# A change to a kernel

A Trainium2 kernel in raw Bass. Each change is traced through the code before it is run; then its result is given, and at the end why.

## The inputs

From the reference program:

~~~python
D_MODEL = 2048
BATCH = 1
SEQ = 256
DEPTH = 1
N_MEM = 256
MEM_HEADS = 4
MEM_HD = 256
BRANCH_WIDTH = 1024
MEM_WIDTH = MEM_HEADS * MEM_HD
HG_HEADS = 8
HG_DK = 128
HG_DV = 128
HG_WIDTH = HG_HEADS * HG_DK
HG_CHUNK = 64
MLA_HEADS = 8
MLA_Q_RANK = 512
MLA_KV_RANK = 512
MLA_NOPE = 128
MLA_ROPE = 64
MLA_V = 128
MLA_QK = MLA_NOPE + MLA_ROPE
MLA_WIDTH = MLA_HEADS * MLA_V
ROPE_THETA = 10000.0
Q_BLOCK = 128
N_BRANCH = 3
D_FF = -(-8 * D_MODEL // (3 * 256)) * 256
ALPHA = (2.0 * DEPTH) ** 0.25
BETA = (8.0 * DEPTH) ** -0.25
LN_EPS = 1e-5
RMS_EPS = 1e-6
IN_SPLITS = (HG_WIDTH, HG_WIDTH, HG_WIDTH, HG_WIDTH, HG_WIDTH,
             MLA_Q_RANK, MLA_KV_RANK, MLA_ROPE, MEM_WIDTH, N_BRANCH * D_MODEL)
IN_WIDTH = sum(IN_SPLITS)
kernel_name = "hybrid_hgrn2_mla_memory_deepnorm_encoder"
_drawn_inputs = setup_inputs
def setup_inputs(seed: int = 0) -> dict:
    key = jax.random.key(seed)
    ks = jax.random.split(key, 24)
    f32 = jnp.float32
    L = DEPTH
    def nrm(k, shape, scale):
        return jax.random.normal(k, shape, f32) * scale
    def gain(k, shape):
        return 1.0 + 0.02 * jax.random.normal(k, shape, f32)
    return {
        "x": nrm(ks[0], (BATCH, SEQ, D_MODEL), 1.0),
        "mem": nrm(ks[1], (BATCH, N_MEM, D_MODEL), 1.0),
        "positions": jnp.tile(jnp.arange(SEQ, dtype=jnp.int32)[None, :], (BATCH, 1)),
        "ln_emb_g": gain(ks[2], (D_MODEL,)),
        "ln_emb_b": nrm(ks[3], (D_MODEL,), 0.02),
        "hgrn_lb_logits": nrm(ks[4], (2, DEPTH + 1, HG_WIDTH), 0.5),
        "w_in": nrm(ks[5], (L, D_MODEL, IN_WIDTH), D_MODEL ** -0.5),
        "hgrn_norm_g": gain(ks[6], (L, HG_DV)),
        "mla_g_cq": gain(ks[7], (L, MLA_Q_RANK)),
        "mla_g_ckv": gain(ks[8], (L, MLA_KV_RANK)),
        "mla_w_uq": nrm(ks[9], (L, MLA_Q_RANK, MLA_HEADS * MLA_QK), MLA_Q_RANK ** -0.5),
        "mla_w_ukv": nrm(ks[10], (L, MLA_KV_RANK, MLA_HEADS * (MLA_NOPE + MLA_V)), MLA_KV_RANK ** -0.5),
        "mem_w_kv": nrm(ks[11], (L, D_MODEL, 2 * MEM_WIDTH), D_MODEL ** -0.5),
        "w_branch": nrm(ks[12], (L, N_BRANCH, BRANCH_WIDTH, D_MODEL), BETA * BRANCH_WIDTH ** -0.5),
        "w_o": nrm(ks[13], (L, D_MODEL, D_MODEL), BETA * D_MODEL ** -0.5),
        "ln1_g": gain(ks[14], (L, D_MODEL)),
        "ln1_b": nrm(ks[15], (L, D_MODEL), 0.02),
        "w_ffn_gate": nrm(ks[16], (L, D_MODEL, D_FF), D_MODEL ** -0.5),
        "w_ffn_up": nrm(ks[17], (L, D_MODEL, D_FF), D_MODEL ** -0.5),
        "w_ffn_down": nrm(ks[18], (L, D_FF, D_MODEL), BETA * D_FF ** -0.5),
        "ln2_g": gain(ks[19], (L, D_MODEL)),
        "ln2_b": nrm(ks[20], (L, D_MODEL), 0.02),
    }
def setup_inputs(seed=0):
    import zlib
    import numpy as np
    out = dict(_drawn_inputs(seed))
    spreads = {}
    factors = {'mem': 3.369,
     'ln_emb_b': 2.709,
     'hgrn_lb_logits': 8.0,
     'hgrn_norm_g': 177.424,
     'mla_g_cq': 8.0,
     'mla_g_ckv': 8.0,
     'mla_w_uq': 3.732,
     'mla_w_ukv': 3.011,
     'mem_w_kv': 3.171,
     'ln1_g': 2.673,
     'ln2_g': 24.731,
     'ln2_b': 24.382,
     'ln1_b': 6.073}
    for name, (base, spread) in spreads.items():
        noise = np.random.default_rng([zlib.crc32(name.encode()), seed]).standard_normal(out[name].shape)
        drawn = base * np.exp(spread * noise) if base else spread * noise
        out[name] = __import__('jax').numpy.asarray(drawn.astype(out[name].dtype))
    for name, factor in factors.items():
        out[name] = (out[name] * factor).astype(out[name].dtype)
    return out
~~~

## The kernel

This version passes the check below. Parts that the changes do not touch are left out, as marked.

~~~python
from contextlib import ExitStack
import numpy as np
import concourse.bass as bass
from concourse import mybir
F32 = mybir.dt.float32
F32R = mybir.dt.float32r
I32 = mybir.dt.int32
ALU = mybir.AluOpType
ACT = mybir.ActivationFunctionType
AX_X = mybir.AxisListType.X
P = 128
D = 2048
T = 256
TT = T // P
KD = D // P
BW = 1024
NB = BW // P
RANK = 512
KR = RANK // P
HEADS = 8
NOPE, ROPE, VD = 128, 64, 128
HALF = ROPE // 2
MEM_HEADS, MEM_HD = 4, 256
DFF = 5632
KF = DFF // P
PIECE = 2048
ALPHA = 2.0 ** 0.25
LN_EPS, RMS_EPS = 1e-5, 1e-6
# ... lines 29 to 31 left out
LEVELS = 8
# ... lines 33 to 40 stand in the diff
for _name, _count in PHASES:
    FIRST[_name] = PIECES
# ... lines 43 to 46 left out
GROUP = {}
_g = 0
for _name, _count in PHASES:
# ... lines 50 to 60 stand in the diff
        self.c, self.i, self.step = c, i, step
    def __add__(self, k):
        return Nth(self.c + k, self.i, self.step)
    def at(self, m):
        assert self.step % m == 0
        return self.c % m
    def over(self, m):
        assert self.step % m == 0
        return self.c // m if self.i is None else self.i * (self.step // m) + self.c // m
    def value(self):
        return self.over(1)
def hg_count(pair, step):
    return 11 * pair + (step if step < 10 else 10)
def encoder_program(nc, stream, mem_t, x, pos, ln_rows, lb_logits, hg_gain, c_gains, inv_freq, identity, level_masks,
# ... lines 75 to 78 left out
    base = -(-nc.sbuf_base // 128) * 128
# ... lines 80 to 87 stand in the diff
    ident = at("ident", 96, [P])
# ... lines 89 to 94 left out
    f_fw = at("f_fw", 104, [HEADS, T])
    f_bw = at("f_bw", 112, [HEADS, T])
    q_hg = at("q_hg", 120, [HEADS, T])
# ... lines 98 to 111 left out
    g_hg = at("g_hg", 128, [HEADS, T])
    q_mem = at("q_mem", 120, [NB, T])
# ... lines 114 to 118 left out
    c_raw = at("c_raw", 180, [2 * KR, T])
    k_rope = at("k_rope", 180, [4, 2, T])
# ... lines 121 to 124 left out
    ym_lo = at("ym_lo", 204, [NB, T], F32R)
# ... lines 126 to 132 stand in the diff
    mem_raw = at("mem_raw", 164, [KD, T])
    mem_hi = at("mem_hi", 180, [KD, T], F32R)
    mem_lo = at("mem_lo", 196, [KD, T], F32R)
    h_tok = at("h_tok", 104, [TT, D])
    ln0_rows = at("ln0_rows", 120, [2, D])
    gate = at("gate", 176, [2, 3, 512])
# ... lines 139 to 146 left out
    def cols(a, b):
        return small[:, a:b]
# ... lines 149 to 152 left out
    hgain = cols(80, 81)
    invf = cols(81, 82)
    cgain = cols(84, 84 + 2 * KR)
    head_rows = cols(92, 96)
    mv = small[:, 96:100].rearrange("p (t k) -> p t k", t=2)
# ... lines 158 to 163 stand in the diff
        side = [ctx.enter_context(nc.psum_tensor(f"side{i}", [P, 512], F32)) for i in range(4)]
        def sem(name):
            return ctx.enter_context(nc.semaphore(name))
        raw_full = [sem(f"raw_full{i}") for i in range(4)]
        h_ready = sem("h_ready")
        l_ready = sem("l_ready")
        piece_used = sem("piece_used")
        pair_free = [sem(f"pair_free{i}") for i in range(2)]
        act_step = sem("act_step")
# ... lines 173 to 179 stand in the diff
        ones_set = sem("ones_set")
        mem_h = sem("mem_h")
        mem_l = sem("mem_l")
# ... lines 183 to 195 left out
        c_squared = sem("c_squared")
        c_summed = sem("c_summed")
        c_var = sem("c_var")
        c_root = sem("c_root")
        c_scaled = sem("c_scaled")
        c_hi_done = sem("c_hi_done")
        c_lo_done = sem("c_lo_done")
        q_rotated = sem("q_rotated")
        k_rotated = sem("k_rotated")
        kz_done = sem("kz_done")
# ... lines 206 to 212 left out
        hg_gated = sem("hg_gated")
# ... lines 214 to 219 stand in the diff
        exped = sem("exped")
# ... lines 221 to 226 left out
        gate_full = [sem(f"gate_full{i}") for i in range(2)]
        merged_sum = sem("merged_sum")
        merged_h = sem("merged_h")
        merged_l = sem("merged_l")
# ... lines 231 to 234 left out
        ff_l = sem("ff_l")
# ... lines 236 to 241 left out
        def wait_taken(eng, g):
            g = g if isinstance(g, Nth) else Nth(g)
            eng.wait_ge(pair_free[g.at(2)], (Nth(g.over(2)) if g.i is None else Nth(g.c // 2, g.i, g.step // 2)).value() + 1)
        def hg_at(n, later):
            k = n - later - HG_SLOT
            return divmod(k, HG_STEPS) if 0 <= k < HG_STEPS * PAIRS else None
        @block.sync
# ... lines 249 to 255 stand in the diff
                rounds = (b - a) // 4
                if rounds > 1:
                    with sp.Fori(0, rounds) as i:
                        for j in range(4):
                            load(Nth(a + j, i, 4))
# ... lines 261 to 271 stand in the diff
                sp.dma_start(ln0_rows[:, r, :], ln_rows[r:r + 1, :].to_broadcast([P, D])).then_inc(rows_in, 16)
            load(Nth(2))
            sp.dma_start(ident[:], identity).then_inc(const_in, 16)
            sp.dma_start(masks[:], level_masks).then_inc(const_in, 16)
            sp.dma_start(small[:, 0:32], lb_logits).then_inc(const_in, 16)
# ... lines 277 to 284 left out
            for t in range(TT):
                sp.dma_start(h_scratch[t * P:(t + 1) * P, :], h_tok[:, t, :]).then_inc(h_saved, 16)
            loads(20, HG_END + 1)
            sp.wait_ge(hg_mult, hg_count(PAIRS - 1, 9) + 1)
            for w in range(4):
# ... lines 290 to 296 stand in the diff
            sp.dma_start(k_mem[:].rearrange("p (u b) t -> p u (b t)", b=2),
                         scratch[U_KM:U_KM + 4].rearrange("u p c -> p u c")).then_inc(mem_back, 16)
# ... lines 299 to 305 stand in the diff
                        load(Nth(first + 3 * cg + b, i, 12))
                        if b == 1:
                            if cg == 0:
                                sp.wait_ge(valued, UNITS_ATTN)
                                for w in range(4):
                                    sp.wait_ge(spilled[w], 16 * (UNITS // 4))
                            wait_taken(sp, Nth(GROUP["branch"] + 3 * (cg - 2) + 2, i, 12))
                            sp.dma_start(gate[:, cg % 2, :, :],
                                         scratch[bass.ds(i * 12 + (U_GATES + 3 * cg), 3)]
                                         .rearrange("u p c -> p u c")).then_inc(gate_full[cg % 2], 16)
            first = FIRST["w_o"]
# ... lines 317 to 327 left out
            for t in range(TT):
                sp.wait_ge(out_rows, t + 1)
                sp.dma_start(out[t * P:(t + 1) * P, :], z[:, t, :]).then_inc(out_done, 16)
            sp.wait_ge(out_done, 16 * TT)
        @block.gpsimd
        def _(pool):
            pool.memset(ones[:], 1.0).then_inc(ones_set, 1)
# ... lines 335 to 341 stand in the diff
                if s == 11:
                    pool.wait_ge(hg_taken, hg_count(p, 9) + 1)
                    o = q_hg[:, 2 * p:2 * p + 2, :]
                    pool.tensor_tensor(dst, o, o, ALU.mult).then_inc(hg_packed_k, 1)
# ... lines 346 to 353 left out
                for hand, src in ((0, pre_c), (1, pre_d)):
                    last = pool.tensor_copy(
# ... lines 356 to 373 stand in the diff
        @block.scalar
        def _(act):
            steps = [0]
            def chain(ins):
                steps[0] += 1
                ins.then_inc(act_step, 1)
# ... lines 380 to 391 stand in the diff
                    if w >= 4:
                        act.wait_ge(spilled[w % 4], 16 * (w // 4))
                    if token_major:
                        src = pair[g % 2][:, j, :]
                        dst = spill[:, w % 4, :]
# ... lines 397 to 403 stand in the diff
                    else:
                        chain(ins)
                    act.dma_start(scratch[w], spill[:, w % 4, :]).then_inc(spilled[w % 4], 16)
# ... lines 407 to 422 stand in the diff
                if n == 3:
# ... lines 424 to 429 left out
                if LN_SLOT < n <= LN_SLOT + 8:
                    b = n - 1 - LN_SLOT
                    act.wait_ge(turned, b + 1)
# ... lines 433 to 446 stand in the diff
                    if 2 <= j <= 8 and j % 2 == 0:
                        if name == "f_fw" and j == 2:
# ... lines 449 to 452 left out
                if j in (4, 8):
                    c = j // 4 - 1
                    take(n, GROUP["i_hg"] + c, v_hg[:, :, c * 512:(c + 1) * 512], ACT.Copy, 512)
                j = n - FIRST["c_q"]
# ... lines 457 to 466 stand in the diff
                for name, dst in (("uq_nope", q_nope), ("uk", k_nope)):
                    j = n - FIRST[name]
                    if 1 <= j <= 2:
                        for b in range(2):
                            take(n, GROUP[name] + 2 * (j - 1) + b, dst[:, 4 * (j - 1) + 2 * b:4 * (j - 1) + 2 * b + 2, :],
                                 ACT.Copy)
                if n == FIRST["uq_rope"] + 1:
                    act.wait_ge(c_lo_done, 1)
                    for b in range(2):
                        take(n, GROUP["uq_rope"] + b, rope_x[:, b, :, :], ACT.Copy)
                j = n - FIRST["uv"]
                if 1 <= j <= 2:
                    take(n, GROUP["uv"] + j - 1, v_mla[:, :, (j - 1) * 512:j * 512], ACT.Copy, 512)
# ... lines 480 to 490 stand in the diff
                    k = hg_count(p, s)
# ... lines 492 to 503 left out
                now = hg_at(n, 3)
# ... lines 505 to 511 stand in the diff
            def attention(n):
# ... lines 513 to 531 left out
                if u is not None:
# ... lines 533 to 535 left out
                    else:
                        b = 2 * (u - HEADS)
                        act.activation(yc_hi[:, b:b + 2, :], side[3][:].rearrange("p (k t) -> p k t", k=2), ACT.Copy)\
                           .then_inc(y_h, 1)
# ... lines 540 to 551 stand in the diff
                                           merged[:, cg % 2, :].rearrange("p (b t) -> p b t", b=2), ACT.Copy)\
                               .then_inc(merged_h, 1)
# ... lines 554 to 560 stand in the diff
            norm_root(2)
            for b in range(8):
                act.wait_ge(turned, 8 + b + 1)
                t, k = b // 4, 4 * (b % 4)
# ... lines 565 to 573 stand in the diff
                        wait_taken(act, Nth(g - 1, i, 2))
                        act.activation(silu[:].rearrange("p (b t) -> p b t", b=2), pair[g % 2][:, :, 0:T], ACT.Silu)\
                           .then_inc(pair_free[g % 2], 1)
                    if j == 3:
                        wait_taken(act, Nth(g + 1, i, 2))
# ... lines 579 to 585 stand in the diff
        def _(dve):
            steps = [0]
            def chain(ins):
                steps[0] += 1
                ins.then_inc(dve_step, 1)
# ... lines 591 to 607 stand in the diff
                chain(last)
                chain(dve.bn_aggr(mv[:, t, :], stats[:, t, :, :].rearrange("p c k -> p (c k)")))
            def want_root():
                dve.tensor_scalar(rstd, mv[:, :, 1], LN_EPS, None, ALU.add).then_inc(var_ready, 1)
# ... lines 612 to 658 left out
            def hg_make(p, s):
# ... lines 660 to 693 left out
                if s < 8:
                    at_ = 2 * T - 4 * T // (2 * w)
                    for tot, f in ((tot_fw, f_fw), (tot_bw, f_bw)):
                        pairs = totals(tot, f)
                        flat = tot[:].rearrange("p h t -> p (h t)")
# ... lines 699 to 705 stand in the diff
# ... lines 706 to 729 left out
            def attention(n):
# ... lines 731 to 746 left out
                if u is not None:
# ... lines 748 to 751 left out
                    else:
                        b = 2 * (u - HEADS)
                        dve.tensor_tensor(yc_lo[:, b:b + 2, :], side[3][:].rearrange("p (k t) -> p k t", k=2),
                                          yc_hi[:, b:b + 2, :].bitcast(F32), ALU.subtract).then_inc(y_l, 1)
            def slot(n):
                if n == 1:
                    for t in range(TT):
# ... lines 759 to 765 stand in the diff
# ... lines 766 to 772 left out
                for d, (name, f) in enumerate((("f_fw", f_fw), ("f_bw", f_bw))):
                    j = n - FIRST[name]
                    if 2 <= j <= 8 and j % 2 == 0:
                        wait_taken(dve, GROUP[name] + j // 2 - 1)
                        for h in (j - 2, j - 1):
                            last = dve.tensor_scalar(f[:, h, :], f[:, h, :], lb_rest[:, d, h:h + 1], lb[:, d, h:h + 1],
# ... lines 779 to 794 stand in the diff
                        dve.wait_ge(c_hi_done, j + 1)
                        dve.tensor_tensor(c_lo[:, s, :], c_raw[:, s, :], c_hi[:, s, :].bitcast(F32), ALU.subtract)\
                           .then_inc(c_lo_done, 1)
# ... lines 798 to 818 left out
# ... lines 819 to 846 stand in the diff
                        free = pair_free[group.at(2)]
                        if b == 0:
                            dve.tensor_tensor(acc, src, by, ALU.mult).then_inc(free, 1)
# ... lines 850 to 873 left out
            def want_root_of_sums(last):
                chain(last)
                for t in range(TT):
                    ins = dve.bn_aggr(mv[:, t, :], stats[:, t, :, :].rearrange("p c k -> p (c k)"))
                chain(ins)
# ... lines 879 to 885 stand in the diff
# ... lines 886 to 891 left out
            n = FIRST["ffn"]
# ... lines 893 to 899 stand in the diff
                        dve.tensor_tensor(ff[:].rearrange("p (b t) -> p b t", b=2), pair[(g0 + 1) % 2][:, :, 0:T],
                                          silu[:].rearrange("p (b t) -> p b t", b=2), ALU.mult).then_inc(pair_free[(g0 + 1) % 2], 1)
                        dve.wait_ge(ff_h, i + 1)
                        dst = bass.ds(i * 2, 2)
                        dve.tensor_tensor(ff_lo[:, dst, :], ff[:].rearrange("p (b t) -> p b t", b=2),
                                          ff_hi[:, dst, :].bitcast(F32), ALU.subtract).then_inc(ff_l, 1)
# ... lines 906 to 913 stand in the diff
# ... lines 914 to 918 left out
        def _(pe):
            def begin(n):
                pe.wait_ge(l_ready, n.value() + 1)
            def begin_group(g):
                g = g if isinstance(g, Nth) else Nth(g)
# ... lines 924 to 931 stand in the diff
                    pe.matmul(out, w_hi[:, k, f], hi[:, a, :], start=first and k == 0, stop=False)
                    pe.matmul(out, w_hi[:, k, f], lo[:, a, :], start=False, stop=False)
# ... lines 934 to 941 stand in the diff
# ... lines 942 to 947 left out
            def f_piece(n, g, half, hi, lo, halves=2):
                begin(n)
                if half == 0:
                    begin_group(g)
                for b in range(2):
                    mm = features(n, pair[g.at(2)][:, b, 0:T], 256, b * P, 8, 8 * half, hi, lo, half == 0,
                                  half == halves - 1)
                mm.then_inc(piece_used, 1)
# ... lines 956 to 966 left out
            def turn(b, src, k0, rows):
# ... lines 968 to 971 left out
                for j in range(4):
# ... lines 973 to 979 stand in the diff
# ... lines 980 to 1050 left out
            def after(n):
# ... lines 1052 to 1058 stand in the diff
                        for b in range(KR):
                            mm = pe.matmul(side[2][:, 0:T], ones[:], c_sq[:, b, :], start=b == 0, stop=b == KR - 1)
                        mm.then_inc(c_summed, 1)
                now = hg_at(n, 1)
                if now:
                    hg_multiply(*now)
                attention(n)
# ... lines 1066 to 1090 stand in the diff
                    n = FIRST[name] + j
# ... lines 1092 to 1099 left out
            for r in range(2):
                n = Nth(FIRST["k_rope"] + r)
                begin(n)
# ... lines 1103 to 1108 stand in the diff
            with pe.Fori(0, 2) as i:
# ... lines 1110 to 1116 stand in the diff
            pe.wait_ge(turned_l, 16)
# ... lines 1118 to 1124 stand in the diff
    w_mem, w_branch, w_o = inputs["mem_w_kv"][0], inputs["w_branch"][0], inputs["w_o"][0]
    w_gate, w_up, w_down = inputs["w_ffn_gate"][0], inputs["w_ffn_up"][0], inputs["w_ffn_down"][0]
    at, begin = 0, {}
    for name, width in (("q", BW), ("i", BW), ("f_fw", BW), ("f_bw", BW), ("g", BW), ("c_q", RANK), ("c_kv", RANK),
                        ("k_rope", ROPE), ("q_mem", BW), ("gates", 3 * D)):
        begin[name] = at
# ... lines 1131 to 1135 left out
    def features(w, c0, width):
        for c in range(c0, c0 + width, 256):
            for half in range(2):
                yield cut(w, 8 * half, 8, slice(c, c + 256))
    def tokens(w, c0, width, quarters=4):
# ... lines 1141 to 1146 left out
    rope = uq + NOPE + np.arange(HALF)
# ... lines 1148 to 1158 stand in the diff
    for part in (0, NOPE):
        for four in range(2):
# ... lines 1161 to 1166 stand in the diff
    for c in range(0, D, 256):
# ... lines 1168 to 1210 left out
~~~

## The check

Each version is built for the chip and then run in the instruction-level simulator with its race detector on. The run must end, and the outputs must be finite and agree with the reference within bounds. A version can fail by a data race, a semaphore race, a deadlock, NaN or inf, wrong values, a read of memory that it has not written, or a refusal by the build. The simulator fills memory that was never written with NaN and refuses most reads of bytes that still belong to an earlier tile.

## Change 1, to the kernel above

~~~diff
--- before.py
+++ after.py
@@ -33,8 +33,8 @@
 PI_A, PI_B = 6.28125, 0.0019350051879882812
 PI_C = 2 * np.pi - PI_A - PI_B
 ROUND = 12582912.0
-PHASES = [("mem_k", 8), ("mem_v", 8), ("q_mem", 8), ("g_hg", 8), ("f_fw", 8), ("f_bw", 8), ("q_hg", 8), ("i_hg", 8),
-          ("c_q", 4), ("c_kv", 4), ("uq_nope", 2), ("uq_rope", 1), ("uk", 2), ("uv", 2), ("k_rope", 2),
+PHASES = [("mem_k", 8), ("mem_v", 8), ("c_q", 4), ("c_kv", 4), ("f_fw", 8), ("f_bw", 8), ("q_hg", 8), ("i_hg", 8),
+          ("uq_nope", 2), ("uq_rope", 1), ("uk", 2), ("uv", 2), ("k_rope", 2), ("q_mem", 8), ("g_hg", 8),
           ("gates", 48), ("branch", 24), ("w_o", 16), ("ffn", 88), ("down", 44)]
 FIRST = {}
 PIECES = 0
@@ -50,11 +50,13 @@
     GROUP[_name] = _g
     _g += GROUPS[_name]
 U_KM, U_VM, U_QM, U_G, U_GATES = 0, 4, 8, 12, 16
+LOOK = 2
 UNITS = U_GATES + 24
 LN_SLOT = 5
-HG_SLOT, HG_STEPS, PAIRS = 57, 12, 4
+HG_SLOT, HG_STEPS, PAIRS = FIRST["i_hg"] + 1, 13, 4
 HG_END = HG_SLOT + HG_STEPS * PAIRS + 3
-ATTN_SLOTS = [84 + 3 * u for u in range(HEADS)] + [114 + 3 * u for u in range(MEM_HEADS)]
+ATTN_SLOTS = [FIRST["q_mem"] + 4 + 4 * u for u in range(HEADS)] + [HG_END + 10 + 3 * u for u in range(MEM_HEADS)]
+assert ATTN_SLOTS[-1] + 4 < FIRST["branch"]
 UNITS_ATTN = len(ATTN_SLOTS)
 class Nth:
     def __init__(self, c, i=None, step=0):
@@ -80,8 +82,8 @@
     def at(name, kb, shape, dt=F32):
         return nc.alloc_sbuf_tensor_at(name, [P] + shape, dt, offset=base + int(kb * KB))
     raw = at("raw", 0, [4, PIECE])
-    weight_hi = at("weight_hi", 32, [2, PIECE], F32R)
-    weight_lo = at("weight_lo", 48, [2, PIECE], F32R)
+    weight_lo = at("weight_lo", 0, [4, PIECE], F32R)
+    weight_hi = at("weight_hi", 32, [4, PIECE], F32R)
     act_hi = at("act_hi", 64, [KD, T], F32R)
     act_lo = at("act_lo", 80, [KD, T], F32R)
     ln2_rows = at("ln2_rows", 64, [2, D])
@@ -126,7 +128,8 @@
     yc_hi = at("yc_hi", 160, [NB, T], F32R)
     yc_lo = at("yc_lo", 168, [NB, T], F32R)
     spill = at("spill", 212, [4, 512])
-    c_sq = at("c_sq", 212, [KR, T])
+    c_sq = at("c_sq", 136, [KR, T])
+    c_rs = at("c_rs", 140, [T])
     rope_x = at("rope_x", 212, [2, 2, T])
     rope_t = at("rope_t", 216, [2, 2, T])
     prob = at("prob", 220, [2, T])
@@ -158,6 +161,7 @@
     rstd = cols(100, 102)
     row_max = cols(104, 106)
     row_sum = cols(106, 108)
+    spare = cols(108, 109)
     stats = small[:, 128:176].rearrange("p (t c k) -> p t c k", t=2, c=4)
     with ExitStack() as ctx:
         pair = [ctx.enter_context(nc.psum_tensor(f"pair{i}", [P, 2, 512], F32)) for i in range(2)]
@@ -173,7 +177,7 @@
         dve_step = sem("dve_step")
         pool_step = sem("pool_step")
         spilled = [sem(f"spilled{i}") for i in range(4)]
-        mem_in = [sem(f"mem_in{i}") for i in range(2)]
+        mem_in = [sem(f"mem_in{i}") for i in range(8)]
         x_in = [sem(f"x_in{i}") for i in range(2)]
         rows_in = sem("rows_in")
         const_in = sem("const_in")
@@ -214,6 +218,8 @@
         yh_h = sem("yh_h")
         yh_l = sem("yh_l")
         g_back = sem("g_back")
+        g_open = sem("g_open")
+        gates_open = sem("gates_open")
         mem_back = sem("mem_back")
         scored = sem("scored")
         maxed = sem("maxed")
@@ -249,7 +255,7 @@
         def _(sp):
             def load(n):
                 if n.c >= 4:
-                    sp.wait_ge(l_ready, (n + -3).value())
+                    sp.wait_ge(piece_used, (n + -3).value())
                 src = stream[n.c] if n.i is None else stream[bass.ds(n.value(), 1)].rearrange("o p c -> p (o c)")
                 sp.dma_start(raw[:, n.at(4), :], src).then_inc(raw_full[n.at(4)], 16)
             def loads(a, b):
@@ -261,11 +267,13 @@
                     a += 4 * rounds
                 for n in range(a, b):
                     load(Nth(n))
-            half = KD // 2
-            sp.dma_start(mem_raw[:, 0:half, :], mem_t[:, 0:half, :]).then_inc(mem_in[0], 16)
-            load(Nth(0))
-            sp.dma_start(mem_raw[:, half:KD, :], mem_t[:, half:KD, :]).then_inc(mem_in[1], 16)
-            load(Nth(1))
+            for c in range(8):
+                two = slice(2 * c, 2 * c + 2)
+                sp.dma_start(mem_raw[:, two, :], mem_t[:, two, :]).then_inc(mem_in[c], 16)
+                if c == 0:
+                    load(Nth(0))
+                if c == 3:
+                    load(Nth(1))
             for t in range(TT):
                 sp.dma_start(h_tok[:, t, :], x[t * P:(t + 1) * P, :]).then_inc(x_in[t], 16)
             for r in range(2):
@@ -290,7 +298,7 @@
                 sp.wait_ge(spilled[w], 16 * (U_G // 4 + 1))
             sp.dma_start(g_hg[:].rearrange("p (u b) t -> p u (b t)", b=2),
                          scratch[U_G:U_G + 4].rearrange("u p c -> p u c")).then_inc(g_back, 16)
-            loads(HG_END + 1, HG_END + 7)
+            loads(HG_END + 1, HG_END + 8)
             sp.wait_ge(yh_l, 1)
             sp.dma_start(q_mem[:].rearrange("p (u b) t -> p u (b t)", b=2),
                          scratch[U_QM:U_QM + 4].rearrange("u p c -> p u c")).then_inc(mem_back, 16)
@@ -299,7 +307,7 @@
             sp.dma_start(v_mem[:].rearrange("p j t c -> p (j t) c"),
                          scratch[U_VM:U_VM + 4].rearrange("u p c -> p u c")).then_inc(mem_back, 16)
             first = FIRST["branch"]
-            loads(HG_END + 7, first)
+            loads(HG_END + 8, first)
             with sp.Fori(0, 2) as i:
                 for cg in range(4):
                     for b in range(3):
@@ -335,7 +343,7 @@
             def hg_pack_k(p, s):
                 k = hg_count(p, s)
                 dst = k_hat[:, k % 2]
-                if s == 10:
+                if s in (10, 12):
                     return
                 if k >= 2:
                     pool.wait_ge(hg_mult, k - 1)
@@ -356,18 +364,14 @@
                         dst.rearrange("p h (b e c) -> p (h b) e c", e=2, c=w)[:, :, hand, :],
                         src[:].rearrange("p h (b e c) -> p (h b) e c", e=2, c=w)[:, :, hand, :])
                 last.then_inc(hg_packed_k, 1)
+            for j in range(2):
+                for g in range(2):
+                    wait_taken(pool, GROUP["c_q"] + 2 * j + g)
+                if j:
+                    pool.wait_ge(c_summed, j)
+                c = c_raw[:, KR * j:KR * (j + 1), :]
+                pool.tensor_tensor(c_sq[:], c, c, ALU.mult).then_inc(c_squared, 1)
             for n in range(HG_SLOT, HG_END + 1):
-                if n == 68 or n == 72:
-                    j = (n - 68) // 4
-                    for g in range(2):
-                        wait_taken(pool, GROUP["c_q"] + 2 * j + g)
-                    if j == 0:
-                        for w in range(4):
-                            pool.wait_ge(spilled[w], 16 * (U_GATES // 4))
-                    else:
-                        pool.wait_ge(c_summed, j)
-                    c = c_raw[:, KR * j:KR * (j + 1), :]
-                    pool.tensor_tensor(c_sq[:], c, c, ALU.mult).then_inc(c_squared, 1)
                 now = hg_at(n, 0)
                 if now:
                     hg_pack_k(*now)
@@ -380,12 +384,10 @@
                 act.wait_ge(act_step, steps[0])
             def split_hi(n):
                 act.wait_ge(raw_full[n.at(4)], (Nth(n.c // 4, n.i, n.step // 4).value() + 1) * 16)
-                if n.c >= 2:
-                    act.wait_ge(piece_used, (n + -1).value())
-                act.activation(weight_hi[:, n.at(2), :], raw[:, n.at(4), :], ACT.Copy).then_inc(h_ready, 1)
+                act.activation(weight_hi[:, n.at(4), :], raw[:, n.at(4), :], ACT.Copy).then_inc(h_ready, 1)
             def ended(n):
                 act.wait_ge(piece_used, n.value() if isinstance(n, Nth) else n)
-            def spill_group(n, g, unit, func, token_major=False):
+            def spill_group(n, g, unit, token_major=False):
                 ended(n)
                 for j in range(2 if token_major else 1):
                     w = unit + j
@@ -397,7 +399,7 @@
                     else:
                         src = pair[g % 2][:, :, 0:T]
                         dst = spill[:, w % 4, :].rearrange("p (b t) -> p b t", b=2)
-                    ins = act.activation(dst, src, func)
+                    ins = act.activation(dst, src, ACT.Copy)
                     if j == (1 if token_major else 0):
                         ins.then_inc(pair_free[g % 2], 1)
                         wait_taken(act, g)
@@ -407,16 +409,16 @@
             def take(n, g, dst, func, columns=T):
                 ended(n)
                 act.activation(dst, pair[g % 2][:, :, 0:columns], func).then_inc(pair_free[g % 2], 1)
-            half = KD // 2
-            for c in range(2):
+            for c in range(8):
+                two = slice(2 * c, 2 * c + 2)
                 act.wait_ge(mem_in[c], 16)
-                act.activation(mem_hi[:, c * half:(c + 1) * half, :], mem_raw[:, c * half:(c + 1) * half, :], ACT.Copy)\
-                   .then_inc(mem_h, 1)
+                act.activation(mem_hi[:, two, :], mem_raw[:, two, :], ACT.Copy).then_inc(mem_h, 1)
                 if c == 0:
                     split_hi(Nth(0))
             split_hi(Nth(1))
+            split_hi(Nth(2))
             def slot(n):
-                split_hi(Nth(n + 1))
+                split_hi(Nth(n + LOOK))
                 if n == 1:
                     act.wait_ge(var_ready, 1)
                     act.activation(rstd, rstd, ACT.Sqrt).then_inc(root_ready, 1)
@@ -433,14 +435,16 @@
                     t, k = b // 4, 4 * (b % 4)
                     act.activation(act_hi[:, k:k + 4, t * P:(t + 1) * P],
                                    side[b % 4][:].rearrange("p (k t) -> p k t", k=4), ACT.Copy).then_inc(turned_h, 1)
-                for name, unit, func in (("mem_k", U_KM, ACT.Copy), ("q_mem", U_QM, ACT.Copy),
-                                         ("g_hg", U_G, ACT.Sigmoid)):
+                for name, unit, count in (("mem_k", U_KM, 8), ("q_mem", U_QM, 8), ("g_hg", U_G, 8),
+                                          ("gates", U_GATES, 48)):
                     j = n - FIRST[name]
-                    if 2 <= j <= 8 and j % 2 == 0:
-                        spill_group(n, GROUP[name] + j // 2 - 1, unit + j // 2 - 1, func)
+                    if 2 <= j <= count and j % 2 == 0:
+                        if name == "q_mem" and j == 2:
+                            act.wait_ge(kz_done, 1)
+                        spill_group(n, GROUP[name] + j // 2 - 1, unit + j // 2 - 1)
                 j = n - FIRST["mem_v"]
                 if j in (4, 8):
-                    spill_group(n, GROUP["mem_v"] + j // 4 - 1, U_VM + 2 * (j // 4 - 1), ACT.Copy, True)
+                    spill_group(n, GROUP["mem_v"] + j // 4 - 1, U_VM + 2 * (j // 4 - 1), True)
                 for name, dst, func in (("f_fw", f_fw, ACT.Sigmoid), ("f_bw", f_bw, ACT.Sigmoid),
                                         ("q_hg", q_hg, ACT.Silu)):
                     j = n - FIRST[name]
@@ -457,10 +461,10 @@
                 if 2 <= j <= 8 and j % 2 == 0:
                     take(n, GROUP["c_q"] + j // 2 - 1, c_raw[:, j - 2:j, :], ACT.Copy)
                 for j in range(2):
-                    if n == 69 + 4 * j:
+                    if n == FIRST["c_q"] + 5 + 4 * j:
                         act.wait_ge(c_var, j + 1)
-                        act.activation(rope_t[:, 1, 0, :], rope_t[:, 1, 0, :], ACT.Sqrt).then_inc(c_root, 1)
-                    if n == 70 + 4 * j:
+                        act.activation(c_rs[:], c_rs[:], ACT.Sqrt).then_inc(c_root, 1)
+                    if n == FIRST["c_q"] + 6 + 4 * j:
                         act.wait_ge(c_scaled, j + 1)
                         act.activation(c_hi[:, KR * j:KR * (j + 1), :], c_raw[:, KR * j:KR * (j + 1), :], ACT.Copy)\
                            .then_inc(c_hi_done, 1)
@@ -480,11 +484,6 @@
                 if n == FIRST["k_rope"] + 2:
                     act.wait_ge(q_rotated, 1)
                     take(n, GROUP["k_rope"], rope_x[:, 0, :, :], ACT.Copy)
-                j = n - FIRST["gates"]
-                if 2 <= j <= 48 and j % 2 == 0:
-                    if j == 2:
-                        act.wait_ge(kz_done, 1)
-                    spill_group(n, GROUP["gates"] + j // 2 - 1, U_GATES + j // 2 - 1, ACT.Sigmoid)
                 now = hg_at(n, 0)
                 if now and now[1] <= 8:
                     p, s = now
@@ -505,7 +504,10 @@
                 if now and now[1] == 11:
                     act.wait_ge(hg_taken, hg_count(*now) + 1)
                     act.activation(hg_rs[:], hg_rs[:], ACT.Sqrt).then_inc(hg_root, 1)
-                if n == HG_END + 3:
+                if n == HG_END + 2:
+                    act.wait_ge(g_back, 16)
+                    act.activation(g_hg[:], g_hg[:], ACT.Sigmoid).then_inc(g_open, 1)
+                if n == HG_END + 4:
                     act.wait_ge(hg_gated, 1)
                     act.activation(yh_hi[:], q_hg[:], ACT.Copy).then_inc(yh_h, 1)
                 attention(n)
@@ -540,12 +542,15 @@
             for n in range(1, FIRST["branch"]):
                 slot(n)
             n = FIRST["branch"]
-            split_hi(Nth(n + 1))
-            spill_group(n, GROUP["gates"] + 23, UNITS - 1, ACT.Sigmoid)
+            split_hi(Nth(n + LOOK))
+            spill_group(n, GROUP["gates"] + 23, UNITS - 1)
             with act.Fori(0, 2) as i:
                 for cg in range(4):
                     for b in range(3):
-                        split_hi(Nth(n + 2 + 3 * cg + b, i, 12))
+                        split_hi(Nth(n + 1 + LOOK + 3 * cg + b, i, 12))
+                        if b == 0:
+                            act.wait_ge(gate_full[cg % 2], (i * 2 + (cg // 2 + 1)) * 16)
+                            act.activation(gate[:, cg % 2], gate[:, cg % 2], ACT.Sigmoid).then_inc(gates_open, 1)
                         if b == 2:
                             act.wait_ge(merged_sum, i * 4 + (cg + 1))
                             act.activation(act_hi[:, bass.ds(i * 8 + 2 * cg, 2), :],
@@ -554,7 +559,7 @@
             n = FIRST["w_o"]
             with act.Fori(0, 4) as i:
                 for j in range(4):
-                    split_hi(Nth(n + 2 + j, i, 4))
+                    split_hi(Nth(n + 1 + LOOK + j, i, 4))
             def norm_root(k):
                 act.wait_ge(var_ready, k)
                 act.activation(rstd, rstd, ACT.Sqrt).then_inc(root_ready, 1)
@@ -565,9 +570,10 @@
                 act.activation(act_hi[:, k:k + 4, t * P:(t + 1) * P],
                                side[b % 4][:].rearrange("p (k t) -> p k t", k=4), ACT.Copy).then_inc(turned_h, 1)
             n = FIRST["ffn"]
+            act.activation(spare, spare, ACT.Silu)
             with act.Fori(0, 22) as i:
                 for j in range(4):
-                    split_hi(Nth(n + 2 + j, i, 4))
+                    split_hi(Nth(n + 1 + LOOK + j, i, 4))
                     if j == 1:
                         g = GROUP["ffn"]
                         ended(Nth(n + 2, i, 4))
@@ -579,7 +585,7 @@
                         act.activation(ff_hi[:, bass.ds(i * 2, 2), :], ff[:].rearrange("p (b t) -> p b t", b=2),
                                        ACT.Copy).then_inc(ff_h, 1)
             n = FIRST["down"]
-            for m in range(n + 2, PIECES):
+            for m in range(n + 1 + LOOK, PIECES):
                 split_hi(Nth(m))
             norm_root(3)
         @block.vector
@@ -591,17 +597,17 @@
                 dve.wait_ge(dve_step, steps[0])
             def split_lo(n):
                 dve.wait_ge(h_ready, (n + 1).value())
-                dve.tensor_tensor(weight_lo[:, n.at(2), :], raw[:, n.at(4), :], weight_hi[:, n.at(2), :].bitcast(F32),
+                dve.tensor_tensor(weight_lo[:, n.at(4), :], raw[:, n.at(4), :], weight_hi[:, n.at(4), :].bitcast(F32),
                                   ALU.subtract).then_inc(l_ready, 1)
-            half = KD // 2
-            for c in range(2):
+            for c in range(8):
                 dve.wait_ge(mem_h, c + 1)
-                s = slice(c * half, (c + 1) * half)
-                dve.tensor_tensor(mem_lo[:, s, :], mem_raw[:, s, :], mem_hi[:, s, :].bitcast(F32), ALU.subtract)\
+                two = slice(2 * c, 2 * c + 2)
+                dve.tensor_tensor(mem_lo[:, two, :], mem_raw[:, two, :], mem_hi[:, two, :].bitcast(F32), ALU.subtract)\
                    .then_inc(mem_l, 1)
                 if c == 0:
                     split_lo(Nth(0))
             split_lo(Nth(1))
+            split_lo(Nth(2))
             def row_stats(t, src):
                 for c in range(4):
                     last = dve.bn_stats(stats[:, t, c, :], src[:, t, c * 512:(c + 1) * 512])
@@ -699,7 +705,7 @@
                         last = dve.tensor_tensor(flat[:, at_:at_ + 2 * n], pairs[:, :, 0], pairs[:, :, 1], ALU.mult)
                 last.then_inc(hg_made, 1)
             def hg_take(p, s):
-                if s == 10:
+                if s in (10, 12):
                     return
                 k = hg_count(p, s)
                 bank = side[k % 2]
@@ -759,7 +765,7 @@
                         dve.wait_ge(x_in[t], 16)
                         row_stats(t, h_tok)
                     want_root()
-                split_lo(Nth(n + 1))
+                split_lo(Nth(n + LOOK))
                 if n == 2:
                     dve.wait_ge(rows_in, 32)
                     norm_rows(1, h_tok, ln0_rows, h_done)
@@ -779,16 +785,16 @@
                                                      ALU.mult, ALU.add)
                         last.then_inc(f_done, 1)
                 for j in range(2):
-                    if n == 69 + 4 * j:
+                    if n == FIRST["c_q"] + 5 + 4 * j:
                         dve.wait_ge(c_summed, j + 1)
-                        dve.tensor_scalar(rope_t[:, 1, 0, :], side[2][:, 0:T], 1.0 / RANK, RMS_EPS, ALU.mult, ALU.add)\
+                        dve.tensor_scalar(c_rs[:], side[2][:, 0:T], 1.0 / RANK, RMS_EPS, ALU.mult, ALU.add)\
                            .then_inc(c_var, 1)
-                    if n == 70 + 4 * j:
+                    if n == FIRST["c_q"] + 6 + 4 * j:
                         dve.wait_ge(c_root, j + 1)
-                        chain(dve.reciprocal(rope_t[:, 1, 0, :], rope_t[:, 1, 0, :]))
+                        chain(dve.reciprocal(c_rs[:], c_rs[:]))
                         for b in range(KR * j, KR * (j + 1)):
                             last = dve.scalar_tensor_tensor(out=c_raw[:, b, :], in0=c_raw[:, b, :],
-                                                            scalar=cgain[:, b:b + 1], in1=rope_t[:, 1, 0, :],
+                                                            scalar=cgain[:, b:b + 1], in1=c_rs[:],
                                                             op0=ALU.mult, op1=ALU.mult)
                         last.then_inc(c_scaled, 1)
                         s = slice(KR * j, KR * (j + 1))
@@ -819,28 +825,28 @@
                 now = hg_at(n, 4)
                 if now and now[1] == 11:
                     hg_norm(now[0])
-                if n == HG_END + 2:
-                    dve.wait_ge(g_back, 16)
+                if n == HG_END + 3:
+                    dve.wait_ge(g_open, 1)
                     dve.wait_ge(hg_normed, 4)
                     dve.tensor_tensor(q_hg[:], q_hg[:], g_hg[:], ALU.mult).then_inc(hg_gated, 1)
-                if n == HG_END + 4:
+                if n == HG_END + 5:
                     dve.wait_ge(yh_h, 1)
                     dve.tensor_tensor(yh_lo[:], q_hg[:], yh_hi[:].bitcast(F32), ALU.subtract).then_inc(yh_l, 1)
                 attention(n)
             for n in range(1, FIRST["branch"]):
                 slot(n)
             n = FIRST["branch"]
-            split_lo(Nth(n + 1))
+            split_lo(Nth(n + LOOK))
             g0 = GROUP["branch"]
             with dve.Fori(0, 2) as i:
                 for cg in range(4):
                     acc = merged[:, cg % 2, :].rearrange("p (b t) -> p b t", b=2)
                     for b in range(3):
                         j = 3 * cg + b
-                        split_lo(Nth(n + 2 + j, i, 12))
+                        split_lo(Nth(n + 1 + LOOK + j, i, 12))
                         dve.wait_ge(piece_used, (Nth(n + 1 + j, i, 12)).value())
                         if b == 0:
-                            dve.wait_ge(gate_full[cg % 2], (i * 2 + (cg // 2 + 1)) * 16)
+                            dve.wait_ge(gates_open, i * 4 + (cg + 1))
                         src = pair[(g0 + j) % 2][:, :, 0:T]
                         by = gate[:, cg % 2, b, :].rearrange("p (b t) -> p b t", b=2)
                         group = Nth(g0 + j, i, 12)
@@ -879,7 +885,7 @@
                 want_root()
             for c in range(4):
                 for j in range(4):
-                    split_lo(Nth(n + 2 + 4 * c + j))
+                    split_lo(Nth(n + 1 + LOOK + 4 * c + j))
                 if c == 0:
                     dve.wait_ge(z_in, 16)
                 dve.wait_ge(piece_used, n + 4 * c + 4)
@@ -893,7 +899,7 @@
             g0 = GROUP["ffn"]
             with dve.Fori(0, 22) as i:
                 for j in range(4):
-                    split_lo(Nth(n + 2 + j, i, 4))
+                    split_lo(Nth(n + 1 + LOOK + j, i, 4))
                     if j == 3:
                         dve.wait_ge(piece_used, Nth(n + 4, i, 4).value())
                         wait_taken(dve, Nth(g0, i, 2))
@@ -906,8 +912,8 @@
             n = FIRST["down"]
             g0 = GROUP["down"]
             for m in range(n + 1, PIECES + 1):
-                if m + 1 < PIECES:
-                    split_lo(Nth(m + 1))
+                if m + LOOK < PIECES:
+                    split_lo(Nth(m + LOOK))
                 if (m - n) % 11 == 0:
                     c = (m - n) // 11 - 1
                     dve.wait_ge(piece_used, m)
@@ -924,8 +930,8 @@
                 if g.c >= 2:
                     wait_taken(pe, g + -2)
             def features(n, out, width, column, kts, k0, hi, lo, first, last):
-                w_hi = weight_hi[:, n.at(2), :].rearrange("p (k c) -> p k c", c=width)
-                w_lo = weight_lo[:, n.at(2), :].rearrange("p (k c) -> p k c", c=width)
+                w_hi = weight_hi[:, n.at(4), :].rearrange("p (k c) -> p k c", c=width)
+                w_lo = weight_lo[:, n.at(4), :].rearrange("p (k c) -> p k c", c=width)
                 for k in range(kts):
                     f = slice(column, column + P)
                     a = k0 + k
@@ -934,8 +940,8 @@
                     mm = pe.matmul(out, w_lo[:, k, f], hi[:, a, :], start=False, stop=last and k == kts - 1)
                 return mm
             def tokens(n, g, k0, hi, lo, first, last):
-                w_hi = weight_hi[:, n.at(2), :].rearrange("p (k c) -> p k c", c=512)
-                w_lo = weight_lo[:, n.at(2), :].rearrange("p (k c) -> p k c", c=512)
+                w_hi = weight_hi[:, n.at(4), :].rearrange("p (k c) -> p k c", c=512)
+                w_lo = weight_lo[:, n.at(4), :].rearrange("p (k c) -> p k c", c=512)
                 begin(n)
                 for t in range(TT):
                     out = pair[g % 2][:, t, :]
@@ -973,7 +979,7 @@
                     mm = pe.transpose(side[b % 4][:, j * P:(j + 1) * P], src[:, t, (k + j) * P:(k + j + 1) * P], ident[:])
                 mm.then_inc(turned, 1)
             def hg_multiply(p, s):
-                if s == 10:
+                if s in (10, 12):
                     return
                 k = hg_count(p, s)
                 bank = side[k % 2]
@@ -1052,7 +1058,7 @@
                 if LN_SLOT <= n < LN_SLOT + 8:
                     turn(n - LN_SLOT, h_tok, 0, h_done)
                 for j in range(2):
-                    if n == 68 + 4 * j:
+                    if n == FIRST["c_q"] + 4 + 4 * j:
                         pe.wait_ge(c_squared, j + 1)
                         if j:
                             pe.wait_ge(c_var, j)
@@ -1066,25 +1072,36 @@
             def f_phase(name, count, hi, lo):
                 for j in range(count):
                     n = FIRST[name] + j
+                    if name == "mem_k":
+                        pe.wait_ge(mem_l, 4 * (j % 2) + 4)
                     f_piece(Nth(n), Nth(GROUP[name] + j // 2), j % 2, hi, lo)
                     after(n)
             def t_phase(name, count, quarters, hi, lo):
                 for j in range(count):
                     n = FIRST[name] + j
+                    if name == "w_o" and j < quarters:
+                        pe.wait_ge(merged_l, 2 * j + 2)
+                    if name == "down" and j < quarters:
+                        pe.wait_ge(ff_l, 2 * j + 2)
                     t_piece(Nth(n), GROUP[name] + j // quarters, j % quarters, quarters, hi, lo)
                     after(n)
             pe.wait_ge(const_in, 16 * 8)
             pe.wait_ge(ones_set, 1)
-            pe.wait_ge(mem_l, 2)
             f_phase("mem_k", 8, mem_hi, mem_lo)
             t_phase("mem_v", 8, 4, mem_hi, mem_lo)
             pe.wait_ge(turned_l, 8)
-            with pe.Fori(0, 10) as i:
-                for j in range(4):
-                    f_piece(Nth(FIRST["q_mem"] + j, i, 4), Nth(GROUP["q_mem"] + j // 2, i, 2), j % 2, act_hi, act_lo)
-            t_phase("i_hg", 8, 4, act_hi, act_lo)
             f_phase("c_q", 4, act_hi, act_lo)
             f_phase("c_kv", 4, act_hi, act_lo)
+            f_piece(Nth(FIRST["f_fw"]), Nth(GROUP["f_fw"]), 0, act_hi, act_lo)
+            after(FIRST["f_fw"])
+            f_piece(Nth(FIRST["f_fw"] + 1), Nth(GROUP["f_fw"]), 1, act_hi, act_lo)
+            f_piece(Nth(FIRST["f_fw"] + 2), Nth(GROUP["f_fw"] + 1), 0, act_hi, act_lo)
+            f_piece(Nth(FIRST["f_fw"] + 3), Nth(GROUP["f_fw"] + 1), 1, act_hi, act_lo)
+            with pe.Fori(0, 5) as i:
+                for j in range(4):
+                    f_piece(Nth(FIRST["f_fw"] + 4 + j, i, 4), Nth(GROUP["f_fw"] + 2 + j // 2, i, 2), j % 2, act_hi,
+                            act_lo)
+            t_phase("i_hg", 8, 4, act_hi, act_lo)
             for name, c in (("uq_nope", 0), ("uq_rope", 0), ("uk", 1)):
                 pe.wait_ge(c_lo_done, c + 1)
                 for j in range(GROUPS[name] // 2):
@@ -1103,6 +1120,8 @@
                 features(n, pair[GROUP["k_rope"] % 2][:, r, 0:T], P, 0, KD, 0, act_hi, act_lo, True, True)\
                     .then_inc(piece_used, 1)
                 after(n.c)
+            f_phase("q_mem", 8, act_hi, act_lo)
+            f_phase("g_hg", 8, act_hi, act_lo)
             f_phase("gates", 48, act_hi, act_lo)
             pe.wait_ge(yh_l, 1)
             pe.wait_ge(y_l, UNITS_ATTN)
@@ -1110,7 +1129,6 @@
                 for j in range(12):
                     hi, lo = ((yh_hi, yh_lo), (ym_hi, ym_lo), (yc_hi, yc_lo))[j % 3]
                     f_piece(Nth(FIRST["branch"] + j, i, 12), Nth(GROUP["branch"] + j, i, 12), 0, hi, lo, 1)
-            pe.wait_ge(merged_l, 8)
             t_phase("w_o", 16, 4, act_hi, act_lo)
             for b in range(8):
                 turn(b, z, 8, h_done)
@@ -1118,7 +1136,6 @@
             with pe.Fori(0, 22) as i:
                 for j in range(4):
                     f_piece(Nth(FIRST["ffn"] + j, i, 4), Nth(GROUP["ffn"] + j // 2, i, 2), j % 2, act_hi, act_lo)
-            pe.wait_ge(ff_l, 22)
             t_phase("down", 44, 11, ff_hi, ff_lo)
 def _pieces(inputs):
     w_in, w_uq, w_ukv = inputs["w_in"][0], inputs["mla_w_uq"][0], inputs["mla_w_ukv"][0]
@@ -1148,11 +1165,11 @@
     ukv = heads[:, None] * (NOPE + VD)
     yield from features(w_mem, 0, BW)
     yield from tokens(w_mem, BW, BW)
-    for name in ("q_mem", "g", "f_fw", "f_bw", "q"):
+    yield from features(w_in, begin["c_q"], RANK)
+    yield from features(w_in, begin["c_kv"], RANK)
+    for name in ("f_fw", "f_bw", "q"):
         yield from features(w_in, begin[name], BW)
     yield from tokens(w_in, begin["i"], BW)
-    yield from features(w_in, begin["c_q"], RANK)
-    yield from features(w_in, begin["c_kv"], RANK)
     for four in range(2):
         yield cut(w_uq, 0, KR, nope[4 * four:4 * four + 4].ravel())
     yield cut(w_uq, 0, KR, np.concatenate([rope.ravel(), (rope + HALF).ravel()]))
@@ -1161,6 +1178,8 @@
             yield cut(w_ukv, 0, KR, (ukv + part + np.arange(P))[4 * four:4 * four + 4].ravel())
     for r in range(2):
         yield cut(w_in, 0, KD, np.tile(begin["k_rope"] + r * HALF + np.arange(HALF), 4))
+    yield from features(w_in, begin["q_mem"], BW)
+    yield from features(w_in, begin["g"], BW)
     for c in range(0, D, 256):
         for b in range(3):
             yield from features(w_in, begin["gates"] + b * D + c, 256)
~~~

### Trace

1. Hunks in order.
- PHASES is reordered: c_q and c_kv move up, q_mem and g_hg move down.
- Constants: `LOOK = 2`, `HG_STEPS` 13, new `ATTN_SLOTS`.
- `weight_lo` goes to KB 0 with four slots, over `raw`; `weight_hi` gets four slots.
- `c_sq` moves from KB 212 to 136; `c_rs` is new at 140; `spare` is new.
- `mem_in` has 8 semaphores; `g_open` and `gates_open` are new.
- SP: loads wait on `piece_used`; memory arrives in 8 chunks; the split before the memory-branch loads moves by one.
- Pool: steps 10 and 12 are skipped; the squares leave the loop, and a wait on `spilled` goes.
- ACT: split ahead by LOOK, Copy spills, the `kz_done` wait moved to q_mem, sigmoids on reload, a Silu on `spare`.
- DVE: matching shifts, and waits on `g_open` and `gates_open`.
- PE: slots at(4), finer `mem_l`, `merged_l` and `ff_l` waits, new phase order.
- `_pieces`: matching order.

2. Phase starts: mem_k 0, mem_v 8, c_q 16, c_kv 20, f_fw 24, f_bw 32, q_hg 40, i_hg 48, uq_nope 56, uq_rope 58, uk 59, uv 61, k_rope 63, q_mem 65, g_hg 73, gates 81, branch 129, w_o 153, ffn 169, down 257, total 301. `_pieces` yields the same order. HG_SLOT = 49, HG_END = 49 + 52 + 3 = 104. ATTN_SLOTS are 69 to 97 by 4, then 114, 117, 120, 123; the assert is 127 < 129.

3. Does `weight_lo` over `raw` lose data? Both are 4 × 8 KB from KB 0, so slot n % 4 coincides exactly, and split_lo subtracts in place. Load n refills the slot after `piece_used` reaches n - 3, meaning piece n - 4 has been multiplied. That also frees `weight_hi[n % 4]`, since split_hi waits for that load. For n = 4 the wait is 1; for n = 60 it is 57. Both buffers are covered by `sp.wait_ge(piece_used, (n + -3).value())`.

4. Memory chunks: mem_k half 0 reads k-tiles 0 to 7, chunks 0 to 3, and waits for `mem_l` 4; half 1 waits for 8. ACT and DVE walk the chunks in the same order, with split 0 after chunk 0. Each PE read follows its count.

5. `c_raw` at KB 180 to 188 lies over `mem_hi`. ACT first takes it at slot 18 after `ended(18)`, and mem_v ends with piece 15. All matmul reads of `mem_hi` are then complete.

6. RMS sums: ACT takes c_q at slots 18 and 20, Pool squares, PE sums in after(20) and after(24), DVE scales at 21/22 and 25/26. PE calls `after(FIRST["f_fw"])`, which is 24. The second square waits for `c_summed` 1, and the second sum for `c_var` 1. The loop after that covers 28 to 47, five trips of four, and i_hg starts at 48.

7. The removed Pool wait was `pool.wait_ge(spilled[w], 16 * (U_GATES // 4))`. `c_sq` no longer overlaps `spill`, but did that wait also protect another buffer? `spill` is 4 × 512 fp32, KB 212 to 220. `rope_x` is KB 212 to 216, the bytes of spill[0] and spill[1]. Formerly the chain Pool wait, `c_squared`, `c_summed`, `c_var`, `c_root`, `c_scaled`, `c_hi_done`, `c_lo_done` carried the spill completions to ACT's `act.wait_ge(c_lo_done, 1)` before the rope take.

8. New order of spills. Units 0 to 3 go out at slots 2 to 8. Units 4 to 7 follow at slots 12 and 16, where `if w >= 4` waits only for the first round (16). Each is read by `act.dma_start(scratch[w], spill[:, w % 4, :]).then_inc(spilled[w % 4], 16)`. The next `spilled` wait in spill_group is for unit 8 at slot 67, value 32.

9. At slot 59 ACT runs `take(n, GROUP["uq_rope"] + b, rope_x[:, b, :, :], ACT.Copy)`, writing KB 212 to 216. The waits before it are `c_lo_done` 1 and `ended(59)`. Neither now descends from units 4 and 5 having reached `spilled[0]`, `spilled[1]` >= 32. SP's printed wait for 64 comes after load 104. ACT issuing the DMA before the Copy does not settle it: the Trainium skill's DMA page makes the completion semaphore the order an author has. `kz_done` at q_mem protects the opposite direction, rope reads before new spills. So a DMA read of `spill` and an ACT write of the same bytes are unordered. Some ACT slot lines (424 to 429, 449 to 452) are left out and are not relied on; no printed line closes this.

10. HG: steps 10 and 12 both return in pack, multiply and take, so `hg_count` stays contiguous. hg_mult 43 is reached at PE slot 49 + 48 + 1 = 98, with load 104 already permitted. Parts of hg_make are left out.

11. Gating: ACT applies the sigmoid at 106, DVE multiplies at 107, ACT splits at 108, DVE sets `yh_l` at 109. Slot 109 needs piece 111, and `loads(HG_END + 1, HG_END + 8)` reaches 111 before SP waits for `yh_l`. That adjustment matches LOOK.

12. Branch entry: is there a similar adjustment? After `loads(HG_END + 8, first)`, pieces up to 128 are loaded. SP's loop loads 129 (b = 0), then 130 (b = 1), then waits for `spilled[w]` >= 16 * 10 = 160 in all four, before loading 131 (b = 2). `spilled[3]` reaches 160 only with unit 39.

13. ACT at n = 129 runs `split_hi(Nth(n + LOOK))` first, piece 131: `raw_full[3]` >= (32 + 1) * 16 = 528, which includes load 131. Only after it comes `spill_group(n, GROUP["gates"] + 23, UNITS - 1)`, unit 39. The slot loop ends at 128, where gates j = 47, so unit 39 was not spilled earlier. ACT waits for load 131, SP for unit 39: a cycle on every schedule. Before the change split_hi needed only 130.

14. Remaining places. Gate sigmoid: ACT waits for `gate_full`, and DVE for `gates_open` i * 4 + cg + 1, four per trip. w_o waits for `merged_l` 2, 4, 6, 8, four k-tiles each; down waits for `ff_l` 2j + 2, four feature blocks per piece. Tails run to piece 300 on both engines. The Silu on `spare` feeds no output.

15. Two faults remain: the missing order between the mem_v spill DMAs and `rope_x` at slot 59, and the cycle at slot 129. The cycle is certain if the run gets there. The missing order also holds whatever the timing, because no printed semaphore path connects the accesses, and it is met 70 slots earlier. The forecast is a data race on KB 212 to 216, with the hang as the close alternative should that overlap not be reported.

Verdict before the run: it fails with a data race (chance of passing: 3 in 100).

### Result

The version failed with a data race.

~~~text
RaceCondition: Single-core race (core 0)
WRITE(rope_x_98) without proper synchronization with prior op READ(spill_95) that updates spilled0 to 32, but this WRITE only waited on spilled0 >= 16. The prior op is SDMA packets on HWDGE queue of Activation (qActDynamicHW) engines 0,1,2,3,4,5,6,7,8,9,10,11,12,13,14,15 (#4 on engine 0).
Prior Instruction I-840 : ACT DMACopy wait:S[act_step]>=1 out=[dt.float32@scratch_set+262144:[[512, 128], [1, 512]]] in=[dt.float32@spill_95_set:[[2048, 128], [1, 512]]] queue=qActDynamicHW mode=Copy oob_is_err=True cce_op=AluOpType.bypass single_packet=False ant_dge_precooked=True  update:S[spilled0]+=16
Current Instruction I-1039 : ACT Activation wait:S[piece_used]>=59 out=[dt.float32@rope_x_98_set:[[1024, 128], [1, 512]]] in=[dt.float32@pair0_set:[[1024, 128], [512, 2], [1, 256]], 0, 1, 0] func=ActivationFunctionType.Copy  update:S[pair_free0]++1
~~~

## Trying a fix

Step 9 found it: `rope_x_98` is the `uq_rope` take behind `piece_used` 59, `spill_95` the DMA of unit 4 that brings `spilled0` to 32. ACT waits for 32 on all four `spilled`, covering 216 to 220 (`rope_t`) too. Step 13's cycle is mended also.

~~~diff
--- before.py
+++ after.py
@@ -476,4 +476,6 @@
                                  ACT.Copy)
                 if n == FIRST["uq_rope"] + 1:
+                    for w in range(4):
+                        act.wait_ge(spilled[w], 16 * (U_QM // 4))
                     act.wait_ge(c_lo_done, 1)
                     for b in range(2):
@@ -543,6 +545,6 @@
                 slot(n)
             n = FIRST["branch"]
+            spill_group(n, GROUP["gates"] + 23, UNITS - 1)
             split_hi(Nth(n + LOOK))
-            spill_group(n, GROUP["gates"] + 23, UNITS - 1)
             with act.Fori(0, 2) as i:
                 for cg in range(4):
@@ -571,5 +573,5 @@
                                side[b % 4][:].rearrange("p (k t) -> p k t", k=4), ACT.Copy).then_inc(turned_h, 1)
             n = FIRST["ffn"]
-            act.activation(spare, spare, ACT.Silu)
+            act.activation(spare, hgain, ACT.Silu)
             with act.Fori(0, 22) as i:
                 for j in range(4):
~~~

Units 0 to 7 give each `spilled` exactly 32 by slot 16, so the wait ends and precedes both rope buffers. Unit 39 needs only `piece_used` 129, with pieces through 130 already split, so SP can then load 131. No printed line writes `spare` before its Silu, so that now reads `hgain`. Left-out SP waits and overlays may still hide another fault, but the printed counts favour a pass. Chance of passing: 70 in 100.

The patched version passed the check.

The pass bears out the waits for 32 as a cure for the race. That they also precede the writes of `rope_t`, and that `hgain` is loaded before the Silu reads it, rests on left-out lines. No run tested the other two hunks alone, and no chip ran the patched version. "Unit 39 needs only `piece_used` 129" is false: `act.wait_ge(spilled[w % 4], 16 * (w // 4))` also asks `spilled[3]` for 144, from unit 35. Given up is splitting piece 131 before that spill; SP's waits and the gate load that follows them could be moved behind load 131 instead.

## Why change 1 failed

The deciding rule is the Trainium skill's DMA page: issuing order is no substitute for the completion semaphore. In the passing kernel, Pool waited for `16 * (U_GATES // 4)`, 64 on each `spilled`, before squaring into `c_sq`, and the chain to `c_lo_done` carried that to ACT. A chip lacks that order too. With 47 slots between issue and overwrite, corrupted `scratch` is possible but unlikely; not run.

The trace in hindsight. Steps 7 to 9 decided it: the removed Pool wait, the shared KB 212 to 216, and no `spilled` 32 before slot 59.

Step 10 errs harmlessly: "with load 104 already permitted". Load 104 waits for `piece_used` 101, and PE has used 99 pieces at slot 98. SP simply passes that load before its `hg_mult` wait.

Steps 12 and 13 hold by the printed counts. The first result stops earlier, so the hang itself was not seen.

Step 14 asked only whether the Silu on `spare` reaches an output, not who writes those bytes. No printed line writes `spare`. Unless a left-out line does, this Silu reads memory that was never written, and step 15's "Two faults remain" leaves that out. The first result stops before it, and the patched version reads `hgain` instead.

To carry over. When a scratch buffer is moved off shared bytes and its wait is dropped, list every other tile on those bytes that relied on that wait through a semaphore chain, and check that each is still ordered after the DMA's full completion count, by a wait of its own or through another chain.
